# A change to a kernel

A Trainium2 kernel in Tile. Each change is traced through the code before it is run; then its result is given, and at the end why.

## The inputs

From the reference program:

~~~python
D_MODEL = 1024
BATCH = 1
SEQ = 1024
DEPTH = 2
CHUNK = 64
Q_BLOCK = 128
ROPE_THETA = 500000.0
NORM_EPS = 1e-6
N_MIXERS = 2
DA_HEADS = 8
DA_HEAD_DIM = D_MODEL // (2 * DA_HEADS)
DA_ROT = DA_HEAD_DIM // 4
MLA_HEADS = 16
MLA_Q_RANK = 384
MLA_KV_RANK = 256
MLA_NOPE = 64
MLA_ROPE = 32
MLA_V = 64
FFN_HIDDEN = 2816
CONV_WIDTH = 3
N_DA_LAYERS = (DEPTH + N_MIXERS - 1) // N_MIXERS
N_MLA_LAYERS = DEPTH // N_MIXERS
kernel_name = "hybrid_diffattn_mla_convffn"
_drawn_inputs = setup_inputs
def setup_inputs(seed: int = 0) -> dict:
    key = jax.random.key(seed)
    ks = jax.random.split(key, 24)
    f32 = jnp.float32
    def nrm(k, shape, scale):
        return jax.random.normal(k, shape, f32) * scale
    def gain(k, shape):
        return 1.0 + 0.01 * jax.random.normal(k, shape, f32)
    mla_in = MLA_Q_RANK + MLA_KV_RANK + MLA_ROPE
    return {
        "x": jax.random.normal(ks[0], (BATCH, SEQ, D_MODEL), f32),
        "attn_norm_g": gain(ks[1], (DEPTH, D_MODEL)),
        "ffn_norm_g": gain(ks[2], (DEPTH, D_MODEL)),
        "da_w_qkv": nrm(ks[3], (N_DA_LAYERS, D_MODEL, 3 * D_MODEL), D_MODEL ** -0.5),
        "da_lam_q1": nrm(ks[4], (N_DA_LAYERS, DA_HEAD_DIM), 0.1),
        "da_lam_k1": nrm(ks[5], (N_DA_LAYERS, DA_HEAD_DIM), 0.1),
        "da_lam_q2": nrm(ks[6], (N_DA_LAYERS, DA_HEAD_DIM), 0.1),
        "da_lam_k2": nrm(ks[7], (N_DA_LAYERS, DA_HEAD_DIM), 0.1),
        "da_subln_g": gain(ks[8], (N_DA_LAYERS, 2 * DA_HEAD_DIM)),
        "da_w_o": nrm(ks[9], (N_DA_LAYERS, D_MODEL, D_MODEL), D_MODEL ** -0.5),
        "mla_w_in": nrm(ks[10], (N_MLA_LAYERS, D_MODEL, mla_in), D_MODEL ** -0.5),
        "mla_q_norm_g": gain(ks[11], (N_MLA_LAYERS, MLA_Q_RANK)),
        "mla_kv_norm_g": gain(ks[12], (N_MLA_LAYERS, MLA_KV_RANK)),
        "mla_w_uq": nrm(ks[13], (N_MLA_LAYERS, MLA_Q_RANK, MLA_HEADS * (MLA_NOPE + MLA_ROPE)), MLA_Q_RANK ** -0.5),
        "mla_w_ukv": nrm(ks[14], (N_MLA_LAYERS, MLA_KV_RANK, MLA_HEADS * (MLA_NOPE + MLA_V)), MLA_KV_RANK ** -0.5),
        "mla_w_o": nrm(ks[15], (N_MLA_LAYERS, MLA_HEADS * MLA_V, D_MODEL), (MLA_HEADS * MLA_V) ** -0.5),
        "ffn_w_up": nrm(ks[16], (DEPTH, D_MODEL, 2 * FFN_HIDDEN), D_MODEL ** -0.5),
        "ffn_conv_w": nrm(ks[17], (DEPTH, CONV_WIDTH, 2 * FFN_HIDDEN), CONV_WIDTH ** -0.5),
        "ffn_conv_b": nrm(ks[18], (DEPTH, 2 * FFN_HIDDEN), 0.01),
        "ffn_w_down": nrm(ks[19], (DEPTH, FFN_HIDDEN, D_MODEL), FFN_HIDDEN ** -0.5),
        "final_norm_g": gain(ks[20], (D_MODEL,)),
    }
def setup_inputs(seed=0):
    import zlib
    import numpy as np
    out = dict(_drawn_inputs(seed))
    spreads = {}
    factors = {'attn_norm_g': 3.952,
     'ffn_norm_g': 6.366,
     'da_subln_g': 7.177,
     'mla_q_norm_g': 8.0,
     'mla_kv_norm_g': 21.677,
     'ffn_conv_b': 6.612,
     'final_norm_g': 34.883}
    for name, (base, spread) in spreads.items():
        noise = np.random.default_rng([zlib.crc32(name.encode()), seed]).standard_normal(out[name].shape)
        drawn = base * np.exp(spread * noise) if base else spread * noise
        out[name] = __import__('jax').numpy.asarray(drawn.astype(out[name].dtype))
    for name, factor in factors.items():
        out[name] = (out[name] * factor).astype(out[name].dtype)
    return out
~~~

## The kernel

This version passes the check below. Parts that the changes do not touch are left out, as marked.

~~~python
from contextlib import ExitStack
from types import SimpleNamespace
import numpy as np
import concourse.bass as bass
import concourse.tile as tile
from concourse import mybir
from concourse.masks import make_identity
F32 = mybir.dt.float32
F32R = mybir.dt.float32r
AF = mybir.ActivationFunctionType
ALU = mybir.AluOpType
AX = mybir.AxisListType
PSUM = bass.MemoryType.PSUM
DRAM = bass.MemoryType.DRAM
P = 128
S = 1024
D = 1024
NT = S // P
KD = D // P
EPS = 1e-6
NEG = -3.0e38
DA_HEADS = 8
DA_ROT = 16
LAMBDA_INIT = 0.8 - 0.6 * float(np.exp(-0.3 * 0))
MLA_HEADS = 16
# ... lines 26 to 40 left out
class Trunk:
# ... lines 42 to 68 left out
    def ring(self, *places):
        return Ring(self, *places)
# ... lines 71 to 79 left out
    def mm3(self, out, lh, ll, rh, rl, first, last, onto=False):
        mm = self.nc.tensor.matmul
        mm(out, lh, rl, start=first, stop=False, skip_group_check=onto)
# ... lines 83 to 119 left out
    def rsqrt(self, ring, r, x, scale):
        nc = self.nc
        v, t = ring([P, 512]), ring([P, 512])
# ... lines 123 to 148 left out
        self.eps = c("eps", [P, 1])
        nc.gpsimd.memset(self.eps, EPS)
        self.ones = c("ones", [P, P], F32R)
        nc.vector.tensor_scalar(self.ones, self.ident, 0.0, 1.0, ALU.mult, ALU.add)
        self.conv = [c(f"conv{l}", [P, 2 * NF, 4]) for l in range(2)]
        self.g_sub = c("g_sub", [P, 1])
        self.neglam = c("neglam", [P, 1])
    def load_constants(self):
        nc, a = self.nc, self.a
        lamv = self.at("h3", [P, 4, 64])
        nc.sync.dma_start(lamv, a["lam"].partition_broadcast(P))
        nc.sync.dma_start(self.g_sub, a["g_sub"])
        for l in range(2):
            nc.sync.dma_start(self.conv[l], a["conv"][l])
        nc.vector.tensor_scalar_mul(self.g_sub, self.g_sub, 1.0 - LAMBDA_INIT)
        dots = self.stat(2)
        for j in range(2):
            nc.vector.tensor_mul(lamv[:, 2 * j, :], lamv[:, 2 * j, :], lamv[:, 2 * j + 1, :])
            nc.vector.reduce_sum(dots[:, j : j + 1], lamv[:, 2 * j, :], axis=AX.X)
        e = self.stat(2)
        nc.scalar.activation(e, dots, AF.Exp)
        nc.vector.tensor_sub(self.neglam, e[:, 1:2], e[:, 0:1])
        nc.vector.tensor_scalar_add(self.neglam, self.neglam, -LAMBDA_INIT)
    def rope(self, ring, acc, cos, sin, half_rot, rows=P):
        nc = self.nc
        r, sw = ring([P, 512]), ring([P, 512])
        swap = [i + half_rot if i < half_rot else i - half_rot if i < 2 * half_rot else i for i in range(32)]
        nc.vector.stream_shuffle(sw[:rows], acc[:rows], swap)
        nc.vector.tensor_mul(r[:rows], acc[:rows], cos[:rows])
        nc.gpsimd.tensor_mul(sw[:rows], sw[:rows], sin[:rows])
        nc.gpsimd.tensor_add(r[:rows], r[:rows], sw[:rows])
        return r
    def turn(self, ring, p, probs):
        out = []
        for g in range(p + 1):
            ps = self.bank()
            which = [(0, 0), (0, 1), (1, 0), (1, 1)] if g < p else [(0, 0), (0, 1), (1, 1)]
            for j, (kb, t) in enumerate(which):
                k = (2 * g + kb) * P
                self.nc.tensor.transpose(ps[:, j * P : (j + 1) * P], probs[t][:, k : k + P], self.ident)
            m = len(which) * P
            x = ring([P, 2, 512], F32R)
            h, l = x[:, 0, :], x[:, 1, :]
            self.hi(h[:, :m], ps[:, :m])
            self.lo(l[:, :m], ps[:, :m], h[:, :m])
            out.append((h, l))
        return out
    @staticmethod
    def key_blocks(p, pt):
        for kb in range(2 * p + 2):
            last = kb == 2 * p + 1
            w = P if last else 2 * P
            yield kb, [x[:, (kb % 2) * 256 : (kb % 2) * 256 + w] for x in pt[kb // 2]], 2 * P - w
    @staticmethod
    def run(gen, n=None):
        while gen and (n is None or n > 0):
            try:
                next(gen[0])
            except StopIteration:
                gen.pop(0)
# ... lines 209 to 215 stand in the diff
            u = []
            if t < n:
                now = attend(t)
                steps.append(now)
                prepare(t)
                u = units(t)
# ... lines 222 to 230 stand in the diff
            self.run(u)
            if before:
                before.product()
            if now:
# ... lines 235 to 240 stand in the diff
        tab = self.at("s12", [P, 2, S])
        self.raw = self.ring(*self.cut("s13"))
        self.w = self.ring("s8", "s9", "s10", "s11")
        R = SimpleNamespace(
            k=self.ring("u0", "u1", "u2"), qh=self.ring("u3", "u4"), v=self.ring("u5", "u6", "u7"),
            P=self.ring("u8", "u9", "u10", "u11", "u12"), pT=self.ring("u13", "u14", "u15"),
            o=self.ring("h2", "h3"), fin=self.ring("h4", "h5", "h6", "h7"),
            rope=self.ring("h8", "h9", "h10", "h11"),
        )
        R.ql = [[self.at(place, [P, 512], F32R) for place in pair] for pair in (("h0", "h1"), ("h12", "h13"))]
        for pair in R.ql:
            for c, other in ((0, slice(64, 128)), (1, slice(0, 64))):
                nc.gpsimd.memset(pair[c][other].bitcast(F32), 0.0)
        heads = [dict(q=[None, None], k=[None, None], v=[None, None]) for _ in range(DA_HEADS)]
        raws = {}
        def fetch_w(h, which):
            if h < DA_HEADS:
                raws[h, which] = self.fetch(a["da_wqkv"][h, which], D)
        def split_w(h, which):
            if h < DA_HEADS:
                raw = raws.pop((h, which))
                w = self.w([P, 2, D], F32R)
                self.hi(w[:, 0, :], raw)
                self.lo(w[:, 1, :], raw, w[:, 0, :], nc.gpsimd)
                heads[h]["w", which] = w[:, 0, :], w[:, 1, :]
        def unit(h, which, half):
            hd = heads[h]
            return self.da_unit(R, H, hd["w", which], which, half, hd, tab)
        x, r = [], {}
        junk = self.at("u15", [P, D])
        part_of = {}
        def fetch_x(i):
            x.append(R.P([P, D]))
            nc.sync.dma_start(x[i], a["x"][i * P : (i + 1) * P, :])
        def fetch_tab(half):
            s = slice(half * 512, half * 512 + 512)
            nc.sync.dma_start(tab[:, :, s], a["rope_da"][:, :, s])
        def squares(i):
            r[i] = self.squares(x[i], junk)
        def norm(i):
            nc.vector.scalar_tensor_tensor(x[i], x[i], r[i], g, ALU.mult, ALU.mult)
        def root(i):
            r[i] = self.root(r[i], D)
        def turn(i, kg):
            ps = part_of[i, kg] = self.bank()
            for k in range(4):
                nc.tensor.transpose(ps[:, k * P : (k + 1) * P], x[i][:, (4 * kg + k) * P : (4 * kg + k + 1) * P], self.ident)
        def parts(i, kg):
            s = slice((i % 4) * P, (i % 4 + 1) * P)
            return part_of[i, kg].rearrange("p (k s) -> p k s", s=P), [H[part][i // 4][kg][:, :, s] for part in range(2)]
        def high(i):
            for kg in range(2):
                src, (hi, lo) = parts(i, kg)
                self.hi(hi, src)
        def low(i):
            for kg in range(2):
                src, (hi, lo) = parts(i, kg)
                self.lo(lo, src, hi)
        def parts_low(i, kg):
            src, (hi, lo) = parts(i, kg)
            self.lo(lo, src, hi)
        def w_high(which):
            raw = raws[0, which]
            w = heads[0]["wt", which] = self.w([P, 2, D], F32R)
            heads[0]["w", which] = w[:, 0, :], w[:, 1, :]
            self.hi(w[:, 0, :], raw)
        def w_low(which):
            w = heads[0]["wt", which]
            self.lo(w[:, 1, :], raws.pop((0, which)), w[:, 0, :])
        accs = {}
        def piece(which, part, ks=range(KD)):
            if which not in accs:
                accs[which] = self.bank("u") if which == 1 else self.big()[:, :512]
            s = slice(part * 256, part * 256 + 256)
            for k in ks:
                wh, wl = (w[:, k * P : (k + 1) * P] for w in heads[0]["w", which])
                rh, rl = (H[p][0][k // 4][:, k % 4, s] for p in range(2))
                self.mm3(accs[which][:, s], wh, wl, rh, rl, k == 0, k == KD - 1)
        def complete(which):
            return self.da_complete(R, accs[which], which, 0, heads[0], tab)
# ... lines 321 to 324 left out
        g = self.gain("s11", a["attn_norm_g"][0])
# ... lines 326 to 371 left out
        high(3)
        norm(4)
        low(3)
        squares(5)
        root(5)
        fetch_x(6)
        fetch_tab(1)
        piece(2, 0)
        norm(5)
        turns(4)
        high(4)
        squares(6)
        root(6)
        low(4)
        fetch_x(7)
        piece(1, 1)
        norm(6)
        turns(5)
        high(5)
        squares(7)
        root(7)
        low(5)
        keys = [complete(1)]
        self.run(keys, 1)
        piece(0, 1)
        norm(7)
        turns(6)
        high(6)
        low(6)
        queries, value = [complete(0)], [complete(2)]
        self.run(queries, 1)
        piece(2, 1, one)
        turns(7)
        high(7)
        piece(2, 1, two)
        low(7)
        self.run(keys)
        self.run(value, 1)
        self.run(queries)
        fetch_w(1, 1)
        self.load_constants()
        region.__exit__(None, None, None)
        self.run(value)
        def prepare(t):
            h, p = divmod(t, 4)
            if p == 0:
                split_w(h + 1, 1)
                fetch_w(h + 1, 0)
            if p == 1:
                split_w(h + 1, 0)
                fetch_w(h + 1, 2)
            if p == 2:
                split_w(h + 1, 2)
            if p == 3:
                fetch_w(h + 2, 1)
            if h + 1 == DA_HEADS:
                prefetch()
        def units(t):
            h, p = divmod(t, 4)
            todo = [[(h, 1, 1), (h, 2, 1)], [(h, 0, 1), (h + 1, 1, 0)], [(h + 1, 0, 0)], [(h + 1, 2, 0)]][p]
# ... lines 432 to 438 stand in the diff
        for k in range(KD):
            wh, wl = (w[:, k * P : (k + 1) * P] for w in W)
            rh, rl = (H[part][half][k // 4][:, k % 4, :] for part in range(2))
            self.mm3(acc, wh, wl, rh, rl, k == 0, k == KD - 1)
            if k == 3:
                yield
        yield from self.da_complete(R, acc, which, half, hd, tab)
    def da_complete(self, R, acc, which, half, hd, tab):
        nc = self.nc
        if which == 2:
            v = R.rope([P, 512])
            nc.scalar.copy(v, acc)
            yield
            hd["v"][half] = x = R.v([P, 2, 512], F32R)
            self.turn_blocks(v, lambda part: x[:, part, :].rearrange("p (k s) -> p k s", s=P))
            return
        s = slice(half * 512, (half + 1) * 512)
        r = self.rope(R.rope, acc, tab[:, 0, s], tab[:, 1, s], DA_ROT // 2)
        yield
        lo, up = slice(0, 64), slice(64, 128)
        if which == 1:
            hd["k"][half] = k = R.k([P, 2, 512], F32R)
            scale = 64 ** -0.5
            for c, own, other in ((0, lo, up), (1, up, lo)):
                nc.scalar.mul(k[own, c, :], r[own], scale)
                nc.vector.scalar_tensor_tensor(k[other, c, :], r[own], scale, k[own, c, :].bitcast(F32), ALU.mult, ALU.subtract)
        else:
            qh, ql = hd["q"][half] = R.qh([P, 2, 512], F32R), R.ql[half]
            for c, own, other in ((0, lo, up), (1, up, lo)):
                self.hi(qh[own, c], r[own])
                self.hi(qh[other, c], r[own])
                self.lo(ql[c][own], r[own], qh[own, c], nc.gpsimd)
    PAIRS = [(q, q + 4) for q in range(4)]
    def project_load(self, i, ks, o_d, raw):
        o = raw([P, 4, P])
        s = slice(i * P, (i + 1) * P)
        self.nc.sync.dma_start(o, o_d[ks[0] : ks[0] + 4, :, s].rearrange("k p s -> p k s"))
        return o
    def project_parts(self, o, ks, W, os):
        oh, ol = (os([P, 4, P], F32R) for _ in range(2))
        self.hi(oh, o)
        self.lo(ol, o, oh, self.nc.gpsimd)
        def into(y, b):
            for j, k in enumerate(ks):
                self.mm3(y, oh[:, j, :], ol[:, j, :], W[k][0][:, b : b + 512], W[k][1][:, b : b + 512], j == 0, j == 3)
        return into
    def project(self, i, ks, W, o_d, os, raw):
        return self.project_parts(self.project_load(i, ks, o_d, raw), ks, W, os)
    def project_first(self, W, o_d, os, x_src, at, early, more):
        nc = self.nc
        X = [None] * NT
        for q, pair in enumerate(self.PAIRS):
            for i in pair:
                X[i] = at(q, i)
                nc.sync.dma_start(X[i], x_src[i * P : (i + 1) * P, :])
                into = self.project(i, range(0, 4), W, o_d, os, self.raw)
                if q < early:
                    for b in (0, 512):
                        y = self.bank("u")
                        into(y, b)
# ... lines 499 to 507 left out
    def project_rest(self, W, o_d, os, X, at, x_d, g, junk, places, sums, early, begin):
        nc = self.nc
        dve, gp = nc.vector, nc.gpsimd
        first, rest = slice(0, 512), slice(512, 1024)
# ... lines 512 to 515 left out
        def load(n):
            if n < NT:
                raws[n] = self.project_load(tiles[n], ks, o_d, self.raw)
        def parts(n):
            return self.project_parts(raws.pop(n), ks, W, os)
        def normed(i, cols):
            return ends[cols.start] if i == NT - 1 else X[i][:, cols]
        def turn(i):
            names = ("B11", "B21") if i < 4 else ("B12", "B22")
            for name, cols in zip(names, (first, rest)):
# ... lines 526 to 542 left out
        def sub(name, q):
# ... lines 544 to 551 left out
            else:
                tmp[name, q] = normed(*{"T2": (q, first), "T3": (q + 4, first), "T4": (q + 4, rest)}[name])
# ... lines 554 to 570 left out
        for n, i in enumerate(tiles):
# ... lines 572 to 577 left out
            into(ys[n][:, first], 0)
            into(ys[n][:, rest], 512)
            load(n + 2)
            if n + 1 < NT:
# ... lines 582 to 589 left out
            if older is not None:
                if a_tile:
                    high("B11", q)
                else:
                    copy(q)
                    if q or "B22" in early:
                        high("B22", q)
            s = self.squares(X[before], junk)
            if older is not None:
                if a_tile:
                    high("B21", q)
                    if older == 1 and "B22" not in early:
# ... lines 602 to 607 left out
            if n == NT - 1:
                start.part(0)
            if older is not None:
                if a_tile:
                    low("B21", q)
                else:
                    both("T1", q, gp)
                    if q or "B22" in early:
# ... lines 616 to 619 left out
                    if "T2" in early:
                        both("T2", q, gp)
            dve.scalar_tensor_tensor(X[before], X[before], r.pop(before), g, ALU.mult, ALU.mult)
        y = ys[NT - 1]
        turn(3)
        X[7] = X[7], at(7, X[7])
        add(7, y, first)
        s1 = self.squares(X[7][1][:, first], junk[:, first])
        start.part(1)
        dve.tensor_scalar(s1, s1, 1.0 / D, EPS, ALU.mult, ALU.add)
# ... lines 630 to 635 left out
        r7 = self.root(s2, D, s1)
        start.part(2, dve)
        for cols, place in ((first, "h12"), (rest, "h13")):
# ... lines 639 to 641 left out
        if "T2" not in early:
# ... lines 643 to 646 left out
        def steps(*todo, now=lambda: None):
            def then():
                for f, *args in todo:
                    f(*args)
            return now, then
        late = [
            steps(),
            steps(),
            steps((copy, 3), (high, "B22", 3), (sub, "T1", 3), (both, "T1", 3, gp), (sub, "T3", 3), (low, "B22", 3), now=lambda: turn(7)),
            steps((sub, "T2", 3), (sub, "T4", 3)),
            steps((both, "T3", 0), (both, "T4", 0)),
            steps(*(() if "T2" in early else ((both, "T2", 2),)), (both, "T3", 1)),
            steps((both, "T2", 3), (both, "T4", 1)),
            steps((both, "T3", 2), (both, "T3", 3)),
            steps((both, "T4", 2)),
            steps((both, "T4", 3)),
# ... lines 663 to 668 left out
    def up(self, layer, pl, g_d, follow):
        nc, a = self.nc, self.a
        add = nc.vector.tensor_add
        ring, sums, tmp, self.raw = self.ring(*pl.w), self.ring(*pl.sums), self.ring(*pl.tmp), self.ring(*pl.raw)
        order = lambda n: (self.ORDER if n >= 7 else self.ORDER0)[n % 7]
        first, rest = slice(0, 512), slice(512, 1024)
        W, raws, made, srcs = {}, {}, {}, {}
        done = SimpleNamespace(hi=0, lo=0)
# ... lines 677 to 679 left out
        def sum_of(f, name):
            (gate, val) = raws[f]
            if (f, name) not in made:
                x, y, op = {
                    "S1": lambda: (val[:, first], val[:, rest], ALU.add),
                    "S2": lambda: (sum_of(f, "S1"), gate[:, first], ALU.subtract),
                    "S3": lambda: (gate[:, first], val[:, first], ALU.subtract),
# ... lines 687 to 691 left out
        def high(upto):
            while done.hi <= upto:
# ... lines 694 to 700 left out
                src = {"A11": gate[:, first], "A12": gate[:, rest], "A22": val[:, rest]}.get(name)
                srcs[n] = sum_of(f, name) if src is None else src
                W[n] = ring([P, 2, 512], F32R)
# ... lines 704 to 710 left out
        def prepare(upto):
# ... lines 712 to 718 left out
        T, late, region, inner = yield SimpleNamespace(part=part, sum=lambda name: sum_of(0, name))
# ... lines 720 to 725 left out
        def conv(f, u):
# ... lines 727 to 740 left out
            return SimpleNamespace(base=base, tap=tap, silu=silu, gated=gated, store=store)
# ... lines 742 to 745 left out
        bank = dict(A11=one[:, rest], S1=one[:, first], S3=one[:, rest], A22=two[:, first], S4=two[:, rest], A12=two[:, first])
        outs = {}
        for j, cols in self.FIRST:
# ... lines 749 to 754 left out
            if cols.stop == 512:
                if name == "A11":
                    u = gate, val = [self.at(place, [P, S]) for place in pl.u[:2]]
                    nc.scalar.copy(val[:, first], out)
                elif name == "S2":
                    add(gate[:, rest], out, val[:, first])
# ... lines 761 to 763 left out
                elif name == "A12":
                    add(gate[:, first], out, val[:, first])
                elif name == "A22":
                    add(val[:, first], out, val[:, rest])
# ... lines 768 to 777 left out
            prepare(upto)
        inner.close()
        region.enter_context(self.tc.manual_schedule(engines={mybir.EngineType.Activation}))
        before = conv(0, u)
        before.base(1)
        closing = None
        for f in range(1, NF):
            X = Y = Z = V = None
            u = gate, val = [self.at(place, [P, S]) for place in (pl.u[2:] if f % 2 else pl.u[:2])]
            for j in range(7):
                n = 7 * f + j
                if j == 0:
                    X = self.bank()
                elif j == 1:
                    Y = self.bank()
                elif j == 2:
                    two = self.big()
                    Z, V = two[:, first], two[:, rest]
# ... lines 796 to 813 left out
                elif j == 5:
                    nc.scalar.copy(gate[:, first], X)
                else:
                    add(val[:, first], V, U2)
# ... lines 818 to 839 left out
        yield pieces, region
# ... lines 841 to 854 left out
    def down(self, layer, pl, g_d, x_d, done, ahead):
        nc, a = self.nc, self.a
        ring, temps = self.ring(*pl.down), self.ring(*[f"h{i}" for i in (9, 8, 3, 0, 5, 6, 7, 4, 1, 2)])
        first, rest = slice(0, 512), slice(512, 1024)
        todo = [(n, (m, *self.DOWN[m]), j) for n, (group, order) in enumerate(self.GROUPS) for m in order for j in group]
        places, blocks, made, ops = {}, {}, {}, {}
        def source(j, name):
            f = 2 * j + (name in ("A12", "A22", "B21", "B22"))
            if name[0] == "A":
                return g_d[f][:, rest if name in ("A21", "A22") else first]
            return a["ffn_down"][layer, f * P : (f + 1) * P, rest if name in ("B12", "B22") else first]
        def fetch(j, name):
            unit, half = self.LIE[name if j < 6 else self.LIE2[name]]
            k = (j - 1) % 5, unit
            if k not in places:
                place = pl.units[unit][k[0]]
# ... lines 871 to 887 left out
        def high(i):
            if i < len(todo):
                n, (m, *names), j = todo[i]
                w = ops[m, j] = ring([P, 4, 512], F32R)
# ... lines 892 to 905 left out
        at = SimpleNamespace(low=0)
        def advance(to, most=2):
# ... lines 908 to 924 left out
        def high_plain(i):
            plain.append(ring([P, 2, D], F32R))
# ... lines 927 to 940 left out
        yield
        high_plain(0)
        yield
# ... lines 944 to 946 left out
        yield
        fetch(1, "A21")
        fetch(1, "B11")
        yield
# ... lines 951 to 953 left out
        yield
# ... lines 955 to 959 left out
        yield
# ... lines 961 to 964 left out
        yield
# ... lines 966 to 972 left out
        before, region = yield
        for t in range(NT):
# ... lines 975 to 1005 left out
        for name, t, cols in (("C11", 0, first), ("C12", 0, rest), ("C21", 2, first), ("C22", 2, rest)):
            C[name] = [X[t + q // 2][:, q % 2, cols] for q in range(4)]
        steps = [done(i, X[i // 2][:, i % 2, :]) for i in range(NT)]
# ... lines 1009 to 1025 left out
        def step(name, *tiles):
            for i in tiles:
                getattr(steps[i], name)()
        i = 0
        for n, (group, names) in enumerate(self.GROUPS):
            last = n + 1 == len(self.GROUPS)
            for x, m in enumerate(names):
                if m in self.ONTO:
                    banks[m] = banks[self.ONTO[m]]
                elif (x + n) % 2 == 0:
                    two = [self.big() for _ in range(2)]
                    banks[m] = [s[:, cols] for s in two for cols in (first, rest)]
# ... lines 1038 to 1059 left out
        if layer == 0:
# ... lines 1061 to 1066 left out
            ahead("first", pl)
# ... lines 1068 to 1081 left out
            yield [lambda i=i: ready(i) for i in range(3, NT)], [lambda i=i: step("turn", i) for i in range(2, NT)]
# ... lines 1083 to 1104 left out
        yield []
    PACKS = [[("q", j), ("kv", 2 * j), ("kv", 2 * j + 1)] for j in range(4)] + [[("q", 4), ("q", 5)], [("q", 6), ("q", 7)]]
    def mla_input(self, W, hts, turns, v_d, heads_of):
# ... lines 1108 to 1116 left out
        g = [self.gain("h8", a["mla_g"][:Q_RANK]), self.gain("h9", a["mla_g"][Q_RANK:])]
# ... lines 1118 to 1125 left out
        cT = SimpleNamespace(q=lambda part, half, k: cq2[part][half] if k == 2 else cq[part][half][:, k, :],
                             kv=lambda part, half, k: ckv[part][half][:, k, :])
        kp = [self.at(f"h{4 + half}", [MLA_ROPE, 512]) for half in range(2)]
        rope, nats = self.ring("h6", "h7"), self.ring("u10", "u11")
        late = SimpleNamespace()
        def latents(i):
            acc = self.big()
            for k in range(KD):
                for b, m, kind in ((0, 384, "q"), (512, 288, "kv")):
                    wh, wl = where[kind, k]
                    self.mm3(acc[:, b : b + m], hts[i][:, 0, k, :], hts[i][:, 1, k, :], wh, wl, k == 0, k == KD - 1)
            nat = nats([P, 672])
            for b, m, off, gain in ((0, 384, 0, g[0]), (512, 256, 384, g[1])):
                d = nat[:, off : off + m]
                r = self.rstd(acc[:, b : b + m], d, m)
                nc.vector.scalar_tensor_tensor(d, acc[:, b : b + m], r, gain, ALU.mult, ALU.mult)
            nc.scalar.copy(nat[:, 640:672], acc[:, 768:800])
            return nat
        def turn(i, nat):
            half = i // 4
            s = slice((i % 4) * P, (i % 4 + 1) * P)
            ps = self.bank()
            for j in range(3):
                nc.tensor.transpose(ps[:, j * P : (j + 1) * P], nat[:, j * P : (j + 1) * P], self.ident)
            v = ps.rearrange("p (k s) -> p k s", s=P)
            for dst, src in ((cq, v[:, 0:2]), (cq2, v[:, 2])):
                h, l = (x[half][:, s] if dst is cq2 else x[half][:, :, s] for x in dst)
                self.hi(h, src)
                self.lo(l, src, h)
            ps = self.bank()
            for j in range(2):
                nc.tensor.transpose(ps[:, j * P : (j + 1) * P], nat[:, (3 + j) * P : (4 + j) * P], self.ident)
            nc.tensor.transpose(ps[:MLA_ROPE, 256:384], nat[:, 640:672], self.ident)
            v = ps[:, :256].rearrange("p (k s) -> p k s", s=P)
            self.hi(ckv[0][half][:, :, s], v)
            self.lo(ckv[1][half][:, :, s], v, ckv[0][half][:, :, s])
            nc.scalar.copy(kp[half][:, s], ps[:MLA_ROPE, 256:384])
        def values(i):
            half = i // 4
            s = slice((i % 4) * P, (i % 4 + 1) * P)
            vs = self.raw([P, D])
            for b, y in ((0, self.bank("u")), (512, self.bank())):
                for k in range(2):
                    ch, cl = (cT.kv(part, half, k)[:, s] for part in range(2))
                    self.mm3(y, ch, cl, late.wv[k][0][:, b : b + 512], late.wv[k][1][:, b : b + 512], k == 0, k == 1)
                if b == 0:
                    heads.own(i, y[:, :P])
                nc.scalar.copy(vs[:, b : b + 512], y)
            nc.sync.dma_start(v_d[:, :, i].rearrange("h p e -> p h e"), vs.rearrange("p (h e) -> p h e", e=P))
        def fetch_tab(half):
            late.tab = [self.at(place, [MLA_ROPE, 512]) for place in ("h12", "h13")]
            for x in range(2):
                nc.sync.dma_start(late.tab[x], a["rope_k"][:, x, half * 512 : (half + 1) * 512])
        def rotary(half):
            r = self.rope(rope, kp[half], *late.tab, MLA_ROPE // 2, MLA_ROPE)
            t = nats([MLA_ROPE, 2, 512], F32R)
            self.hi(t[:, 0, :], r[:MLA_ROPE])
            self.lo(t[:, 1, :], r[:MLA_ROPE], t[:, 0, :], nc.gpsimd)
            heads.rotary(half, t)
        nat = {}
        readies, turns = turns
# ... lines 1187 to 1195 stand in the diff
                    turns.pop(0)()
            if i in (1, 5):
                latent_tiles(i // 4)
            if i == 1:
                late.wv = [self.split(f"s{4 + k}", self.fetch(a["mla_wuv"][k * P : (k + 1) * P, :], D)) for k in range(2)]
                heads = heads_of(cT)
            if i == 4:
                fetch_tab(0)
            if 0 <= i - 1 < NT:
                turn(i - 1, nat.pop(i - 1))
            if i >= 2:
                values(i - 2)
            if i == 5:
                rotary(0)
                fetch_tab(1)
# ... lines 1211 to 1216 stand in the diff
        pairs = MLA_HEADS // 2
# ... lines 1218 to 1229 stand in the diff
        def split_w(p):
            raw = raws["w"]
            W[p] = [self.at(x, [P, D], F32R) for x in (w_places[p % 2] if p else self.cut("s9"))]
            self.hi(W[p][0], raw)
            self.lo(W[p][1], raw, W[p][0], nc.gpsimd)
        def fetch_v(p):
            raws["v"] = self.fetch(v_d[p].rearrange("p k e -> p (k e)"), D)
        def split_v(p):
            rv = raws["v"].rearrange("p (k h e) -> p k h e", h=2, e=64)
            V[p] = v = v_ring([P, NT, 2, 2, 64], F32R)
            self.hi(v[:, :, :, 0, :], rv)
            self.lo(v[:, :, :, 1, :], rv, v[:, :, :, 0, :], nc.gpsimd)
        def q_unit(h, half):
            if half == 0:
                heads[h]["q"] = q_ring([P, 2, S], F32R)
            q = heads[h]["q"]
            acc = self.bank()
            off = (h % 2) * 384
            for k in range(3):
                wh, wl = (w[:, off + k * P : off + (k + 1) * P] for w in W[h // 2])
                self.mm3(acc, wh, wl, cT.q(0, half, k), cT.q(1, half, k), k == 0, k == 2)
            yield
            s = slice(half * 512, (half + 1) * 512)
            t = t_ring([P, 512])
            nc.vector.tensor_mul(t, acc, cs[:, s])
            self.hi(q[:, 0, s], t)
            self.lo(q[:, 1, s], t, q[:, 0, s], nc.gpsimd if h > 1 else None)
        def k_unit(p, half):
            acc = self.bank()
            for k in range(2):
                wh, wl = (w[:, 768 + k * P : 768 + (k + 1) * P] for w in W[p])
                self.mm3(acc, wh, wl, cT.kv(0, half, k), cT.kv(1, half, k), k == 0, k == 1)
            yield
            s = slice(half * 512, (half + 1) * 512)
            for j in range(2):
                k = heads[2 * p + j]["k"] = kT[(2 * p + j) % 4]
                src = acc[j * 64 : j * 64 + 64]
                self.hi(k[0:64, 0, s], src)
                self.lo(k[0:64, 1, s], src, k[0:64, 0, s])
        def pair_units(p):
            return [
                lambda: k_unit(p, 0), lambda: k_unit(p, 1),
                lambda: q_unit(2 * p, 0), lambda: q_unit(2 * p, 1),
                lambda: q_unit(2 * p + 1, 0), lambda: q_unit(2 * p + 1, 1),
# ... lines 1274 to 1281 stand in the diff
            hi, lo = (V[0][:, i, :, part, :] for part in range(2))
            y = y.rearrange("p (h e) -> p h e", e=64)
            self.hi(hi, y)
            self.lo(lo, y, hi)
        def k_tiles(n):
            kT.extend(self.at(place, [P, 2, S], F32R) for place in k_places[len(kT) : n])
        def rotary(half, t):
            k_tiles(1)
            s = slice(half * 512, (half + 1) * 512)
            for x, r0 in enumerate((64, 96)):
                self.hi(kT[0][r0 : r0 + 32, :, s], t, nc.vector if x else None)
        def share(j, half):
            k_tiles(j + 1)
            s = slice(half * 512, (half + 1) * 512)
            self.hi(kT[j][64:128, :, s], kT[0][64:128, :, s])
        def prepare(t):
            p, u = divmod(t, 8)
            if t == 0:
                fetch_w(1)
            if t == 1:
                split_w(1)
                k_tiles(4)
            if 3 <= t < 7:
                share(2 + (t - 3) // 2, (t - 3) % 2)
            for at, ahead, f in ((2, 1, fetch_v), (4, 1, split_v), (5, 2, fetch_w), (7, 2, split_w)):
                if u == at and p + ahead < pairs:
                    f(p + ahead)
            if t >= 4 * MLA_HEADS - 10:
                prefetch[0]()
        def units(t):
            p, u = divmod(t, 8)
            if t == 0:
                return [u() for u in pair_units(0)[1::2]]
            at = (2, 3, 4, 5, 6, 7) if p == 0 else (0, 1, 3, 4, 5, 7)
            return [pair_units(p + 1)[i]() for i in range(6) if at[i] == u and p + 1 < pairs]
        def attend(t):
# ... lines 1318 to 1327 stand in the diff
        self.l, self.probs = [], []
    def turn(self):
        self.pt = self.k.turn(self.R.pT, self.p, self.probs)
class DaStep(Step):
    def __init__(self, k, R, h, p, heads, o_d):
        super().__init__(k, R, h, p, heads)
        self.dst = o_d[h, :, (p // 2) * 512 : (p // 2 + 1) * 512]
    def scores(self, j):
        k, nc, hd = self.k, self.k.nc, self.hd
        i = 2 * self.p + j
        n = (i + 1) * P
        qh, ql = hd["q"][i // 4]
        qs = slice((i % 4) * P, (i % 4 + 1) * P)
        nm, l = k.stat(2), k.stat(2)
        one = n <= 512
        sc = []
        for c in range(2):
            if c == 0 or not one:
                ps = k.big()
            sc.append(ps[:, c * 512 : c * 512 + n] if one else ps[:, :n])
        for b, m in blocks(n):
            kt = hd["k"][b // 512]
            for c in range(2):
                nc.tensor.matmul(sc[c][:, b : b + m], ql[c][:, qs], kt[:, c, :m], start=True, stop=False)
                nc.tensor.matmul(sc[c][:, b : b + m], qh[:, c, qs], kt[:, c, :m], start=False, stop=True)
        for c in range(2):
            if not one:
                nc.vector.memset(sc[c][0:64, n - 64 : n], NEG)
                nc.vector.tensor_reduce(nm[:, c : c + 1], sc[c], axis=AX.X, op=ALU.max, negate=True)
        if one:
            both = ps.rearrange("p (c n) -> p c n", c=2)
            nc.vector.memset(both[0:64, :, n - 64 : n], NEG)
            nc.vector.tensor_reduce(nm, both[:, :, :n], axis=AX.X, op=ALU.max, negate=True)
        pr = []
        for c in range(2):
            if c == 0 or not one:
                tile = self.R.P([P, S])
            e = tile[:, c * 512 : c * 512 + n] if one else tile[:, :n]
            nc.scalar.activation(e, sc[c], AF.Exp, bias=nm[:, c : c + 1], accum_out=l[:, c : c + 1])
            pr.append(e)
        self.l.append(l)
        self.probs.append(pr)
    def weigh(self, j):
        k, nc, l = self.k, self.k.nc, self.l[j]
        p0, p1 = self.probs[j]
        w = k.stat()
        nc.vector.reciprocal(l, l)
        nc.scalar.mul(w, l[:, 1:2], k.neglam)
        k.scale(p0, l[:, 0:1], "P" if self.p < 2 else "A")
        nc.vector.scalar_tensor_tensor(p0, p1, w, p0, ALU.mult, ALU.add)
        self.probs[j] = p0
    def product(self):
        k, nc, p = self.k, self.k.nc, self.p
        cols = slice((p % 2) * 256, (p % 2 + 1) * 256)
        half = p // 2
        self.last = ("o", half) in self.hd
        if not self.last:
            self.hd["o", half] = self.R.o([P, 512])
        self.o = self.hd["o", half]
        o = k.bank()[:, :256]
        for kb, (ah, al), c0 in k.key_blocks(p, self.pt):
# ... lines 1389 to 1391 left out
        if self.last:
            sq, self.sh, self.sl = (self.R.fin([P, 512], dt) for dt in (F32, F32R, F32R))
# ... lines 1394 to 1396 left out
    def finish(self):
# ... lines 1398 to 1403 left out
        r = self.R.fin([P, 512])
        k.rsqrt(self.R.fin, r, ss, 1.0 / P)
        nc.vector.scalar_tensor_tensor(r, self.o, k.g_sub, r, ALU.mult, ALU.mult)
        nc.sync.dma_start(self.dst, r)
class MlaStep(Step):
    def __init__(self, k, R, h, p, heads, V, o_d):
        super().__init__(k, R, h, p, heads)
        self.V = V
        self.dst = o_d[h // 2, (h % 2) * 64 : (h % 2) * 64 + 64, (p // 2) * 512 : (p // 2 + 1) * 512]
    def scores(self, j):
# ... lines 1414 to 1419 left out
        if j == 0 or n > 512:
            self.e = self.R.P([P, S])
# ... lines 1422 to 1433 left out
    def product(self):
# ... lines 1435 to 1437 left out
        first = ("o", half) not in self.hd
        if first:
            self.hd["o", half] = self.R.o([64, 512])
# ... lines 1441 to 1448 left out
        if not first:
# ... lines 1450 to 1452 left out
def kernel_body(tc, a, out):
    with ExitStack() as ctx:
# ... lines 1455 to 1458 left out
        o_d = [dram(f"o_d{l}", [KD, P, S]) for l in range(2)]
        v_d = dram("v_d", [KD, P, NT, P])
        x_d = [dram(f"x_d{l}", [S, D]) for l in range(3)]
        g_d = [dram(f"g_d{l}", [NF, P, S]) for l in range(2)]
        units = lambda *ids: [f"u{i}" for i in ids]
# ... lines 1464 to 1492 left out
        step, finish, rest = prefetcher(a["da_w_o"], W, slots(*range(8)), units(10, 11, 12, 13))
        k.diff_attention(o_d[0], step)
        finish()
        first = {}
        def at(q, i):
            if i == q:
                first[q] = k.cut(f"s{8 + q}")
            return first[q][i // 4]
        X = k.project_first(W, o_d[0], k.ring(*k.cut("s12", 512)), a["x"], at, 2, rest)
        k.raw = k.ring("u14", "u15")
        pl = SimpleNamespace(
            T=dict(B11=slots(0, 1), B21=slots(2, 3), B22=slots(8, 9), T1=slots(12, 13), T2=slots(10, 11), T3=slots(4, 5), T4=slots(6, 7)),
            w=units(12, 13, 11, 10, 0, 1), sums=halves(9, 10, 11, 3, 8, 0), tmp=halves(1, 2, 4, 5, 6, 7), u=units(8, 9, 2, 3), t=units(6, 7),
            raw=units(14, 15, 4, 5),
            down=slots(0, 1, 4, 5, 13, 12, 10, 11), X=slots(2, 3, 6, 7),
        )
        s8, s9 = pieces("s8"), pieces("s9")
        pl.units = [["u12", s8[1], s9[1], "u6", "u7"], units(4, 9, 0, 5, 8), ["u1", "u14", "u11", s8[0], "u2"], ["u13", "u15", "u10", s9[0], "u3"]]
        W_in, hts = [], []
        more = SimpleNamespace()
        ht_ring = k.ring(*slots(4, 5, 13, 0, 1, 10, 11, 12))
# ... lines 1514 to 1522 left out
        def ahead(m, pl):
            if m == "M7":
                more.g = k.gain("u12", a["attn_norm_g"][1])
                for j, place in enumerate((s8[1](), s9[1](), "u4", "u5")):
                    fetch_in(j, 960, place)
            if m == "M4":
                fetch_in(4, 768, "u14")
                fetch_in(5, 768, "u15")
                k.raw = k.ring("u14", "u15")
            if m == "first":
                part_in("u6", "u7", 0)
                part_in("u8", "u9", 1)
            if m == "second":
                part_in("u1", "u2", 2)
                part_in("u3", "u0", 3)
            if m == "third":
                part_in("u4", "u5", 4)
                part_in(*k.cut("s8"), 5)
        def done(i, x):
            st = SimpleNamespace()
            def squares():
                nc.sync.dma_start(x_d[1][i * P : (i + 1) * P, :], x)
                if i in (0, 2):
                    more.junk = k.at(("u0", "u13")[i // 2], [P, D])
                if i == 4:
                    more.junk = k.at("h11", [P, D], mybir.dt.bfloat16)
# ... lines 1549 to 1558 left out
            return SimpleNamespace(squares=squares, root=root, norm=norm, turn=turn)
        follow = k.down(0, pl, g_d[0], x_d[0], done, ahead)
        up = k.up(0, pl, g_d[0], follow)
        operands = k.project_rest(
            W, o_d[0], k.ring(*halves(0, 1, 2, 3)), X, lambda i, x: k.at(f"u{i}", [P, D]), x_d[0],
            k.gain(pl.u[1], a["ffn_norm_g"][0]), k.at(pl.u[0], [P, D]), pl.T, k.ring(*halves(4, 5, 6, 7)), ("T1",), lambda: next(up))
        turns = follow.send(up.send(operands))
        k.raw = k.ring("u14", "u15")
        heads = k.mla_input(W_in, hts, turns, v_d, lambda cT: k.mla_heads(cT, v_d, o_d[1]))
        W = []
        step, finish, rest = prefetcher(a["mla_w_o"], W, slots(2, 3, 6, 7, 1, 10, 0, 11), units(6, 7, 8, 9))
        heads.rest(step)
        finish()
        places = iter(units(2, 3, 4, 5, 12, 13, 10, 11))
        X = k.project_first(W, o_d[1], k.ring(*halves(0, 1, 2, 3)), x_d[1], lambda q, i: k.at(next(places), [P, D]), 0, rest)
        pl = SimpleNamespace(
            T=dict(B11=slots(4, 9), B21=slots(12, 8), B22=slots(5, 13), T1=slots(6, 7), T2=slots(2, 3), T3=slots(10, 11), T4=slots(0, 1)),
            w=units(6, 7, 9, 8, 2, 3), sums=halves(9, 10, 11, 3, 8, 0), tmp=halves(1, 2, 4, 5, 6, 7), u=units(0, 1, 12, 13), t=units(10, 11),
            raw=units(14, 15, 4, 5),
            down=slots(4, 9, 10, 11, 6, 7, 2, 3), X=slots(12, 8, 0, 1),
        )
        s5, s13 = pieces("s5"), pieces("s13")
        pl.units = [["u6", s5[1], s13[1], "u10", "u11"], units(4, 1, 2, 5, 0), ["u3", "u14", "u9", s5[0], "u12"], ["u7", "u15", "u8", s13[0], "u13"]]
        y_ring = k.ring(*units(11, 2, 0, 1, 4, 5, 14, 15))
        def done(i, x):
            st = SimpleNamespace()
# ... lines 1585 to 1607 left out
            return SimpleNamespace(squares=squares, root=root, norm=norm, rest=rest, half=half)
        def ahead(m, pl):
            if m == "M7":
                more.g = k.gain("u6", a["final_g"])
                more.junk = k.at("u10", [P, D])
        follow = k.down(1, pl, g_d[1], x_d[2], done, ahead)
        up = k.up(1, pl, g_d[1], follow)
        operands = k.project_rest(
            W, o_d[1], k.ring(*halves(0, 1, 2, 3)), X, lambda i, x: x, x_d[2],
            k.gain(pl.u[1], a["ffn_norm_g"][1]), k.at(pl.u[0], [P, D]), pl.T, k.ring(*halves(4, 5, 6, 7)), ("T1", "T2", "B22"), lambda: next(up))
# ... lines 1618 to 1622 left out
def layouts(x, attn_norm_g, ffn_norm_g, da_w_qkv, da_lam_q1, da_lam_k1, da_lam_q2, da_lam_k2,
# ... lines 1624 to 1626 left out
    tok = lambda t: t.reshape(NT, P, -1)
    a = {"x": c(x[0]), "attn_norm_g": attn_norm_g, "ffn_norm_g": ffn_norm_g}
    w = da_w_qkv[0].reshape(KD, P, 3, DA_HEADS, P)
    a["da_wqkv"] = c(w.transpose(3, 2, 1, 0, 4).reshape(DA_HEADS, 3, P, D))
# ... lines 1631 to 1640 left out
    q = mla_w_uq[0].reshape(3, P, MLA_HEADS, 96)
# ... lines 1642 to 1678 left out
~~~

## The check

Each version is built for the chip and then run in the instruction-level simulator with its race detector on. The run must end, and the outputs must be finite and agree with the reference within bounds. A version can fail by a data race, a semaphore race, a deadlock, NaN or inf, wrong values, a read of memory that it has not written, or a refusal by the build. The simulator fills memory that was never written with NaN and refuses most reads of bytes that still belong to an earlier tile. Tile gives a tile its slot at its first write; tiles of one tag take their slots in the order in which the code first writes them, while other ready work may be reordered; a deadlock over slots is found when the kernel is built.

## Change 1, to the kernel above

~~~diff
--- before.py
+++ after.py
@@ -209,7 +209,7 @@
                 continue
             if n is not None:
                 n -= 1
-    def steps(self, attend, units, prepare, n):
+    def steps(self, attend, units, prepare, n, apart=False):
         steps = []
         for t in range(n + 2):
             now = before = None
@@ -222,9 +222,13 @@
                 now.scores(0)
             if 0 < t <= n:
                 before = steps[t - 1]
-            self.run(u, 1)
+            alone = u[:-1] if apart else []
+            if alone:
+                u = u[-1:]
+            self.run(alone or u, 2 if alone else 1)
             if before:
                 before.turn()
+            self.run(alone)
             if now:
                 now.weigh(0)
                 now.scores(1)
@@ -235,6 +239,7 @@
                 now.weigh(1)
             if t >= 2:
                 steps[t - 2].finish()
+            yield
     def diff_attention(self, o_d, prefetch):
         nc, a = self.nc, self.a
         H = [[[self.at(f"s{4 * half + 2 * part + g}", [P, 4, 512], F32R) for g in range(2)] for half in range(2)] for part in range(2)]
@@ -432,7 +437,7 @@
             if h + 1 == DA_HEADS:
                 todo = [[(h, 1, 1)], [(h, 0, 1)], [(h, 2, 1)], []][p]
             return [unit(*u) for u in todo if u[0] < DA_HEADS]
-        self.steps(lambda t: DaStep(self, R, *divmod(t, 4), heads, o_d), units, prepare, 4 * DA_HEADS)
+        self.run([self.steps(lambda t: DaStep(self, R, *divmod(t, 4), heads, o_d), units, prepare, 4 * DA_HEADS, True)])
     def da_unit(self, R, H, W, which, half, hd, tab):
         nc = self.nc
         acc = self.bank("u")
@@ -1187,9 +1192,11 @@
         for i in range(NT + 2):
             if readies:
                 readies.pop(0)()
+            if i == NT - 2:
+                heads.share(1, 0)
+                heads.first(0, 2)
             if i == NT - 1:
-                heads.share(1, 0)
-                heads.first()
+                heads.first(4)
             if i < NT:
                 nat[i] = latents(i)
                 if turns:
@@ -1211,6 +1218,8 @@
             if i == NT:
                 rotary(1)
                 heads.share(1, 1)
+            if i >= 7:
+                heads.early()
         return heads
     def mla_heads(self, cT, v_d, o_d):
         nc, a = self.nc, self.a
@@ -1218,12 +1227,12 @@
         heads = [dict() for _ in range(MLA_HEADS)]
         W, V, raws = {}, {}, {}
         w_places = [("u2", "u3"), ("u4", "u5")]
-        v_ring, q_ring, t_ring = self.ring("s13", "s4"), self.ring("s1", "s10", "s5", "s9"), self.ring("h10", "h11", "h8")
-        k_places, kT = ["s0", "s11", "s12", "s8"], []
+        v_ring, q_ring, t_ring = self.ring("s13", "s4"), self.ring("s1", "s11", "s5", "s9"), self.ring("h10", "h11", "h8")
+        k_places, kT = ["s0", "s10", "s12", "s8"], []
         cs = self.at("u13", [P, S])
         nc.sync.dma_start(cs, a["rope_q"])
         R = SimpleNamespace(
-            P=self.ring("u6", "u7", "u8", "u9", "u12"), pT=self.ring("u0", "u1", "u10", "u11"), o=self.ring("h4", "h5", "h6", "h7"),
+            P=self.ring("u12", "u6", "u7", "u8", "u9"), pT=self.ring("u0", "u1", "u10", "u11"), o=self.ring("h4", "h5", "h6", "h7"),
         )
         def fetch_w(p):
             raws["w"] = self.fetch(a["mla_w"][p], D)
@@ -1274,8 +1283,8 @@
             ]
         fetch_w(0)
         split_w(0)
-        def first():
-            self.run([u() for u in pair_units(0)[::2]])
+        def first(*which):
+            self.run([pair_units(0)[x]() for x in which])
         def own(i, y):
             if i == 0:
                 V[0] = v_ring([P, NT, 2, 2, 64], F32R)
@@ -1318,10 +1327,13 @@
             h, u = divmod(t, 4)
             return MlaStep(self, R, h, ((3, 2, 1, 0) if h + 1 == MLA_HEADS else (1, 0, 3, 2))[u], heads, V, o_d)
         prefetch = []
+        work = [self.steps(attend, units, prepare, 4 * MLA_HEADS)]
+        def early():
+            self.run(work, 1)
         def rest(step):
             prefetch.append(step)
-            self.steps(attend, units, prepare, 4 * MLA_HEADS)
-        return SimpleNamespace(first=first, own=own, rotary=rotary, share=share, rest=rest)
+            self.run(work)
+        return SimpleNamespace(early=early, first=first, own=own, rotary=rotary, share=share, rest=rest)
 class Step:
     def __init__(self, k, R, h, p, heads):
         self.k, self.R, self.h, self.p, self.hd, self.heads = k, R, h, p, heads[h], heads
~~~

### Trace

1. The hunks in order.
 - `steps`: gains `apart=False`, splits the unit list into `alone` and `u`, and gains a `yield` at the end of each `t`, so it becomes a generator. It touches PSUM tags and rings through the units it runs.
 - `diff_attention`: drives that generator through `self.run([...])` with `apart` True.
 - `mla_input` loop: `heads.share(1, 0)` and `heads.first(0, 2)` move to `i == 6`, `heads.first(4)` stays at `i == 7`, and `heads.early()` is new for `i >= 7`.
 - `mla_heads` rings: `s10` and `s11` are exchanged between `q_ring` and `k_places`; the `P` ring now starts at `u12`.
 - `first(*which)`: picks units by index.
 - `work`, `early`, `rest`: one generator, advanced by one `t` per `early`, finished by `rest`.

2. Is the generator consumed properly? `run(gen, n)` calls `next(gen[0])`, pops on StopIteration without counting it, and lowers `n` after a yield. With `n=None` it drains. So `self.run([self.steps(...)])` runs all 34 trips of differential attention. `self.run(work, 1)` runs one trip, up to the `yield` that stands inside the `for t` loop. The call in `rest` continues from the next `t`. `prefetch[0]()` is reached only for `t >= 54`, after `rest` has appended `step`. This closes.

3. Differential attention with `apart`.
 - At t=0, `units(0)` gives (0,1,1) and (0,2,1). `alone` holds the first and `u` the second.
 - `run(alone, 2)` passes the yield at `k == 3` and the one after `rope`; `before.turn()` follows; `run(alone)` writes the keys. Then come `weigh(0)`, `scores(1)` and the whole second unit.
 - At t=3 there is one unit, so `alone` is empty and `run(u, 1)` is the old call.
 - Can the earlier key write displace keys still needed? `R.k` has three places and key tile (h,1) is number 2h+1, so it replaces number 2h-2, which is (h-1,0). That tile is last read in the scores of t=4h-1, traced before t=4h. Tile (h+1,0) replaces (h-1,1), with the same last reader. No displacement.
 - The value unit still runs directly before `before.product()`, in the order it had.

4. The exchanged slots. `ht_ring` is slots 4, 5, 13, 0, 1, 10, 11, 12; if taken in token-tile order, `hts[5]` is `s10` and `hts[6]` is `s11`. The lines that call the ring are left out.
 - On that order, `share(1, 0)` at i=6 first writes `kT[1]` in `s10`, whose reader `latents(5)` ran at i=5.
 - `first(0, 2)` at i=6 takes `s1` for `heads[0]["q"]`; `hts[4]` was read at i=4.
 - `first(4)` at i=7 takes `s11`; `hts[6]` was read at i=6.
 - The exchange therefore suits the earlier calls. Had `kT[1]` stayed in `s11`, its write at i=6 would have preceded the read in `latents(6)`.

5. Inputs of the moved `first` calls. `pair_units(0)[0]`, `[2]` and `[4]` are `k_unit(0, 0)`, `q_unit(0, 0)` and `q_unit(1, 0)`, all of half 0. Half 0 consists of token tiles 0 to 3, written by `turn(0)` to `turn(3)`; `turn(3)` runs at i=4. `rotary(0)` runs at i=5. So these reads at i=6 and i=7 are covered.

6. What `early` runs at i=7. `NT` is 8, and the order within that trip is:
 - `first(4)`, then `nat[7] = latents(7)`;
 - `turn(i - 1, nat.pop(i - 1))`, which is `turn(6)`;
 - `values(5)`;
 - `heads.early()`, which runs t=0.

 In t=0, `attend(0)` gives h=0, p=1: query blocks 2 and 3 and 512 keys, all of half 0. `prepare(0)` only calls `fetch_w(1)`. Then `u = units(0)` executes `if t == 0: return [u() for u in pair_units(0)[1::2]]`, giving `k_unit(0, 1)`, `q_unit(0, 1)` and `q_unit(1, 1)`. These are the half 1 units.

7. Is half 1 of the latents complete at that point? `turn(i, nat)` writes columns `slice((i % 4) * P, (i % 4 + 1) * P)` of half `i // 4`.
 - `turn(4)` at i=5 writes columns 0:128 of half 1.
 - `turn(5)` at i=6 writes 128:256.
 - `turn(6)` at i=7 writes 256:384.
 - `turn(7)`, for 384:512, runs at i=8.

 The half 1 tiles come from `latent_tiles(1)` at i=5; its body is left out, but `self.hi(ckv[0][half][:, :, s], v)` inside `turn` is the writer printed for these columns.

8. Do the units read those columns? `k_unit(0, 1)` issues `self.mm3(acc, wh, wl, cT.kv(0, half, k), cT.kv(1, half, k), ...)`, and `cT.kv` returns `ckv[part][half][:, k, :]`, all 512 columns. `q_unit(0, 1)` does the same with `cq` and with `cq2[part][half]`. Columns 384:512 of both the high and low parts are therefore moving operands before their first write.

9. Could laziness or scheduling save this read?
 - `apart` is False for this attention, so `self.run(u, 1)` drives `k_unit(0, 1)` through all its matmuls to its `yield`, and `self.run(u)` drains all three units, still inside t=0 and i=7.
 - Scheduling does not help either. Dependencies follow the traced order: a read traced before `turn(7)` makes that later write wait for the read, not the reverse.
 - It is thus no unordered race; the order is fixed the wrong way round. The bytes read are either unwritten or left by the place's earlier tenant.
 - The finding is that the first early trip starts one `i` too soon for its half 1 units.

10. Remaining places at i=8 and i=9.
 - `self.raw` on `u14`/`u15` alternates: `values(5)`, `fetch_w(1)`, `values(6)`, then `split_w(1)` reads the second place, then `values(7)`, `fetch_v(1)`. The weights survive until their split.
 - `split_w(1)` writes `u4`, `u5` at i=8, after `latents(7)` has finished with the input weights there.
 - `fetch_v(1)` at t=2 follows `values(7)`, so `v_d[1]` is complete.
 - `R.o` takes `h4` at t=1, after `rotary(1)` has read `kp`. These close.
 - The rotary rows of keys half 1 are written at i=8, before t=2 (p=3) needs them at i=9.

11. Weighing. Two slot steps lean on left-out lines but show no fault in the printed code. The read in steps 7 and 8 is certain on every schedule: `k_unit(0, 1)` at i=7 takes 128 columns that `turn(7)` writes only at i=8. The simulator should stop at the matmul, either on unwritten bytes or on bytes still belonging to an earlier tile, before a NaN or wrong value can reach an output. The forecast is a failure by a read of unwritten or foreign memory.

Verdict before the run: it reads memory that it has not written, or goes out of bounds (chance of passing: 3 in 100).

### Result

The version read memory that it had not written, or went out of bounds.

~~~text
RuntimeError: Attempt to read data for sbuf tensor s7_1972_11546 (id: 1459) accessed memory that's potentially conflicting with
  - s7_1673_9167 (line 58, 
~~~

## Trying a fix

Steps 6 to 9 found it: at i=7, before `turn(7)`, the half 1 units read all 512 columns. The message reads `s7_1972_11546` (id 1459), likely a half 1 latent tile, and names earlier tenant `s7_1673_9167`; it is cut after line 58. Moving the units to t=1 keeps all early trips.

~~~diff
--- before.py
+++ after.py
@@ -1320,5 +1320,5 @@
         def units(t):
             p, u = divmod(t, 8)
-            if t == 0:
+            if t == 1:
                 return [u() for u in pair_units(0)[1::2]]
             at = (2, 3, 4, 5, 6, 7) if p == 0 else (0, 1, 3, 4, 5, 7)
~~~

At i=8 `turn(7)`, `rotary(1)` and `share(1, 1)` precede t=1, so the units read complete latents. Steps t=0 and t=1 need only half 0; t=2 is the first to score half 1. At u=0 and u=1 no pair 1 unit stands. The unit bank now spans `before.turn()`, as in later trips. The chief risk is a place in left-out lines that t=0 still takes too early at i=7. Chance of passing: 85 in 100.

The patched version passed the check.

The run confirms that moving the half 1 units to t=1 cures the fault in the simulator; the patched version was not run on a chip. All three early trips stay. The three half 1 units now stand one trip later, in t=1. `s7` as a half 1 latent tile remains a guess at left-out lines, marked likely in the try. The printed code shows no other place that needs the same mend.

## Why change 1 failed

The deciding rule, that bytes of an earlier tile may not be read, comes from the check's description and the message. In the kernel before the change, these units ran only in `rest`, after the whole input loop, so every latent column was written before them.

A chip would be harmed: by the code, the matmuls would use stale values for those tokens. Not run.

The trace in hindsight. The trace found the cause, and steps 7 and 8 decide it. Step 9 left open "either unwritten or left by the place's earlier tenant"; the message settles the tenant. Step 3 places `before.turn()` in t=0, but `before` is `None` there and the call first runs at t=1; the outcome does not turn on it. Step 11's stop at the matmul is unconfirmed, since the message as printed names no instruction. Step 4 assumed the `ht_ring` order, and step 10's raw-buffer account rests on the left-out body of `fetch`. The patched version keeps the slot exchange and the timetable of step 10, and its pass supports both in the simulator only.

To carry over. When work is moved ahead of a producing loop's end, compare the full column range its operands read with the range written up to that point of the code; here a half needed all four `turn` calls.
